# Converting streamed weight chunks to the hi/lo float32r pair two at a time on ScalarE and VectorE

A Trainium2 kernel in raw Bass, reviewed for correctness before it was run.

## The reference

~~~python
import jax, jax.numpy as jnp
from jax import lax
import numpy as np
D_MODEL = 2048
BATCH = 1
SEQ = 256
DEPTH = 2
CHUNK = 64
N_MIXERS = 2
N_A = (DEPTH + N_MIXERS - 1) // N_MIXERS
N_B = DEPTH // N_MIXERS
NORM_EPS = 1e-6
SGU_BLOCK = 128
SGU_WIDTH = 2 * D_MODEL
SGU_GROUPS = 16
SGU_GROUP_DIM = SGU_WIDTH // SGU_GROUPS
MLA_HEADS = 16
Q_LORA_RANK = 448
KV_LORA_RANK = 512
QK_NOPE_DIM = 128
QK_ROPE_DIM = 64
V_HEAD_DIM = 128
MLA_WIDTH = MLA_HEADS * V_HEAD_DIM
ROPE_THETA = 10000.0
Q_BLOCK = 128
def rms_norm(x, g):
    xf = x.astype(jnp.float32)
    y = xf * lax.rsqrt(jnp.mean(xf * xf, axis=-1, keepdims=True) + NORM_EPS)
    return (y * g.astype(jnp.float32)).astype(x.dtype)
def layer_norm(x, g):
    xf = x.astype(jnp.float32)
    mu = jnp.mean(xf, axis=-1, keepdims=True)
    var = jnp.mean(jnp.square(xf - mu), axis=-1, keepdims=True)
    return ((xf - mu) * lax.rsqrt(var + NORM_EPS) * g.astype(jnp.float32)).astype(x.dtype)
def apply_rope(x, cos, sin):
    xf = x.astype(jnp.float32)
    x1, x2 = jnp.split(xf, 2, axis=-1)
    return jnp.concatenate([x1 * cos - x2 * sin, x1 * sin + x2 * cos], axis=-1).astype(x.dtype)
def sgu_mixer(h, w_in, norm_g, w_s, b_s, w_out):
    B, S, _ = h.shape
    u, v, z = jnp.split(h @ w_in, 3, axis=-1)
    u = jax.nn.gelu(u, approximate=False)
    v = layer_norm(jax.nn.gelu(v, approximate=False), norm_g)
    t_chunk = jnp.arange(SGU_BLOCK) // CHUNK
    mask = (t_chunk[None, :] <= t_chunk[:, None]).astype(w_s.dtype)
    w = w_s * mask[None]
    vb = v.reshape(B, S // SGU_BLOCK, SGU_BLOCK, SGU_GROUPS, SGU_GROUP_DIM)
    vm = jnp.einsum('gts,bnsgc->bntgc', w, vb) + b_s.T[:, :, None]
    y = u * vm.reshape(B, S, SGU_WIDTH) * jax.nn.silu(z)
    return y @ w_out
def chunk_causal_attention(q_nope, q_rope, k_nope, k_rope, v):
    B, S, H, _ = q_nope.shape
    nqb = S // Q_BLOCK
    scale = (QK_NOPE_DIM + QK_ROPE_DIM) ** -0.5
    k_chunk = jnp.arange(S) // CHUNK
    def to_blocks(t):
        return jnp.moveaxis(t.reshape(B, nqb, Q_BLOCK, *t.shape[2:]), 1, 0)
    def one_block(args):
        idx, qn, qr = args
        s = (jnp.einsum('bqhd,bkhd->bhqk', qn, k_nope)
             + jnp.einsum('bqhd,bkd->bhqk', qr, k_rope)).astype(jnp.float32) * scale
        q_chunk = (idx * Q_BLOCK + jnp.arange(Q_BLOCK)) // CHUNK
        mask = k_chunk[None, :] <= q_chunk[:, None]
        p = jax.nn.softmax(jnp.where(mask, s, -1e30), axis=-1).astype(v.dtype)
        return jnp.einsum('bhqk,bkhd->bqhd', p, v)
    out = lax.map(one_block, (jnp.arange(nqb), to_blocks(q_nope), to_blocks(q_rope)))
    return jnp.moveaxis(out, 0, 1).reshape(B, S, H, V_HEAD_DIM)
def mla_mixer(h, w_in, q_norm_g, kv_norm_g, w_uq, w_ukv, w_out):
    B, S, _ = h.shape
    o1 = Q_LORA_RANK
    o2 = o1 + KV_LORA_RANK
    o3 = o2 + QK_ROPE_DIM
    cq, ckv, k_rope, z = jnp.split(h @ w_in, [o1, o2, o3], axis=-1)
    q = (rms_norm(cq, q_norm_g) @ w_uq).reshape(B, S, MLA_HEADS, QK_NOPE_DIM + QK_ROPE_DIM)
    kv = (rms_norm(ckv, kv_norm_g) @ w_ukv).reshape(B, S, MLA_HEADS, QK_NOPE_DIM + V_HEAD_DIM)
    q_nope, q_rope = q[..., :QK_NOPE_DIM], q[..., QK_NOPE_DIM:]
    k_nope, v = kv[..., :QK_NOPE_DIM], kv[..., QK_NOPE_DIM:]
    pos = jnp.arange(S, dtype=jnp.float32)
    inv_freq = ROPE_THETA ** (-jnp.arange(0, QK_ROPE_DIM, 2, dtype=jnp.float32) / QK_ROPE_DIM)
    ang = pos[:, None] * inv_freq[None, :]
    cos, sin = jnp.cos(ang), jnp.sin(ang)
    q_rope = apply_rope(q_rope, cos[:, None, :], sin[:, None, :])
    k_rope = apply_rope(k_rope, cos, sin)
    o = chunk_causal_attention(q_nope, q_rope, k_nope, k_rope, v)
    y = o.reshape(B, S, MLA_WIDTH) * jax.nn.silu(z)
    return y @ w_out
def first_inputs(seed: int = 0) -> dict:
    key = jax.random.key(seed)
    ks = jax.random.split(key, 17)
    f32 = jnp.float32
    D = D_MODEL
    def nrm(k, shape, s):
        return jax.random.normal(k, shape, f32) * s
    def gain(k, shape):
        return 1.0 + 0.05 * jax.random.normal(k, shape, f32)
    mla_in_cols = Q_LORA_RANK + KV_LORA_RANK + QK_ROPE_DIM + MLA_WIDTH
    return {
        'x': nrm(ks[0], (BATCH, SEQ, D), 1.0),
        'c': nrm(ks[1], (BATCH, D), 1.0),
        'ada_w': nrm(ks[2], (DEPTH, D, 3 * D), 0.5 * D ** -0.5),
        'ada_b': nrm(ks[3], (DEPTH, 3 * D), 0.01),
        'pre_g': gain(ks[4], (DEPTH, D)),
        'post_g': gain(ks[5], (DEPTH, D)),
        'sgu_w_in': nrm(ks[6], (N_A, D, 3 * SGU_WIDTH), D ** -0.5),
        'sgu_norm_g': gain(ks[7], (N_A, SGU_WIDTH)),
        'sgu_w_s': nrm(ks[8], (N_A, SGU_GROUPS, SGU_BLOCK, SGU_BLOCK), SGU_BLOCK ** -0.5),
        'sgu_b_s': gain(ks[9], (N_A, SGU_GROUPS, SGU_BLOCK)),
        'sgu_w_out': nrm(ks[10], (N_A, SGU_WIDTH, D), SGU_WIDTH ** -0.5),
        'mla_w_in': nrm(ks[11], (N_B, D, mla_in_cols), D ** -0.5),
        'mla_q_norm_g': gain(ks[12], (N_B, Q_LORA_RANK)),
        'mla_kv_norm_g': gain(ks[13], (N_B, KV_LORA_RANK)),
        'mla_w_uq': nrm(ks[14], (N_B, Q_LORA_RANK, MLA_HEADS * (QK_NOPE_DIM + QK_ROPE_DIM)), Q_LORA_RANK ** -0.5),
        'mla_w_ukv': nrm(ks[15], (N_B, KV_LORA_RANK, MLA_HEADS * (QK_NOPE_DIM + V_HEAD_DIM)), KV_LORA_RANK ** -0.5),
        'mla_w_out': nrm(ks[16], (N_B, MLA_WIDTH, D), MLA_WIDTH ** -0.5),
    }
def first_block(x, c, ada_w, ada_b, pre_g, post_g, sgu_w_in, sgu_norm_g, sgu_w_s, sgu_b_s, sgu_w_out,
              mla_w_in, mla_q_norm_g, mla_kv_norm_g, mla_w_uq, mla_w_ukv, mla_w_out):
    cond = jax.nn.silu(c)
    for i in range(DEPTH):
        mod = cond @ ada_w[i] + ada_b[i]
        shift, scale, gate = jnp.split(mod, 3, axis=-1)
        h = rms_norm(x, pre_g[i]) * (1 + scale[:, None, :]) + shift[:, None, :]
        j = i // N_MIXERS
        if i % N_MIXERS == 0:
            y = sgu_mixer(h, sgu_w_in[j], sgu_norm_g[j], sgu_w_s[j], sgu_b_s[j], sgu_w_out[j])
        else:
            y = mla_mixer(h, mla_w_in[j], mla_q_norm_g[j], mla_kv_norm_g[j], mla_w_uq[j], mla_w_ukv[j], mla_w_out[j])
        x = x + gate[:, None, :] * rms_norm(y, post_g[i])
    return x
DEPTH_2 = 1
HG_HEADS = 8
HG_KDIM = 128
HG_VDIM = 128
HG_QF = HG_HEADS * HG_KDIM
HG_WIDTH = HG_HEADS * HG_VDIM
HG_CHUNK = 64
AT_HEADS = 16
AT_KV_HEADS = 2
AT_HEAD_DIM = 64
AT_GROUP = AT_HEADS // AT_KV_HEADS
AT_WIDTH = AT_HEADS * AT_HEAD_DIM
AT_KV_WIDTH = AT_KV_HEADS * AT_HEAD_DIM
WINDOW = 128
BLOCK = 128
D_FF = 4 * D_MODEL
EPS = 1e-6
SPLIT_SIZES = (HG_QF, HG_QF, HG_WIDTH, HG_WIDTH, AT_WIDTH, AT_KV_WIDTH, AT_KV_WIDTH, D_MODEL, D_MODEL)
D_IN = sum(SPLIT_SIZES)
def rmsnorm(x, g):
    xf = x.astype(jnp.float32)
    y = xf * lax.rsqrt(jnp.mean(xf * xf, axis=-1, keepdims=True) + EPS)
    return (y * g.astype(jnp.float32)).astype(x.dtype)
def alibi_slopes(n):
    return jnp.asarray(2.0 ** (-8.0 * (np.arange(n, dtype=np.float32) + 1.0) / n), dtype=jnp.float32)
def hgrn2(q, f_logit, i, lb):
    bsz, t_len, _ = q.shape
    n_chunks = t_len // HG_CHUNK
    c = HG_CHUNK
    lb = lb.astype(jnp.float32)
    qf = jax.nn.silu(q.astype(jnp.float32))
    fg = lb + (1.0 - lb) * jax.nn.sigmoid(f_logit.astype(jnp.float32))
    kf = 1.0 - fg
    logf = jnp.log(fg)
    def chunks(a, d):
        return a.reshape(bsz, n_chunks, c, HG_HEADS, d).transpose(0, 1, 3, 2, 4)
    q_c = chunks(qf, HG_KDIM)
    k_c = chunks(kf, HG_KDIM)
    g_c = chunks(logf, HG_KDIM)
    v_c = chunks(i.astype(jnp.float32), HG_VDIM)
    cum = jnp.cumsum(g_c, axis=3)
    ref = cum[:, :, :, c // 2 - 1:c // 2]
    a = jnp.einsum('bnhck,bnhsk->bnhcs', q_c * jnp.exp(cum - ref), k_c * jnp.exp(ref - cum))
    causal = jnp.tril(jnp.ones((c, c), dtype=bool))
    a = jnp.where(causal, a, 0.0)
    o_intra = jnp.einsum('bnhcs,bnhsv->bnhcv', a, v_c)
    last = cum[:, :, :, -1:]
    q_out = q_c * jnp.exp(cum)
    k_state = k_c * jnp.exp(last - cum)
    decay_last = jnp.exp(last[:, :, :, 0, :])
    def step(state, xs):
        qo, ks, vs, dl = xs
        o = jnp.einsum('bhck,bhkv->bhcv', qo, state)
        state = dl[..., None] * state + jnp.einsum('bhck,bhcv->bhkv', ks, vs)
        return state, o
    xs = (jnp.moveaxis(q_out, 1, 0), jnp.moveaxis(k_state, 1, 0),
          jnp.moveaxis(v_c, 1, 0), jnp.moveaxis(decay_last, 1, 0))
    s0 = jnp.zeros((bsz, HG_HEADS, HG_KDIM, HG_VDIM), jnp.float32)
    _, o_inter = lax.scan(step, s0, xs)
    o = o_intra + jnp.moveaxis(o_inter, 0, 1)
    return o.transpose(0, 1, 3, 2, 4).reshape(bsz, t_len, HG_HEADS, HG_VDIM)
def swa_sinks(q, k, v, sinks):
    bsz, t_len = q.shape[0], q.shape[1]
    nb = t_len // BLOCK
    qb = q.reshape(bsz, nb, BLOCK, AT_KV_HEADS, AT_GROUP, AT_HEAD_DIM)
    pad = jnp.zeros((bsz, BLOCK, AT_KV_HEADS, AT_HEAD_DIM), k.dtype)
    def band(a):
        ap = jnp.concatenate([pad, a], axis=1).reshape(bsz, nb + 1, BLOCK, AT_KV_HEADS, AT_HEAD_DIM)
        return jnp.concatenate([ap[:, :-1], ap[:, 1:]], axis=2)
    kb = band(k)
    vb = band(v)
    scale = AT_HEAD_DIM ** -0.5
    s = jnp.einsum('bnqhgd,bnkhd->bnhgqk', qb, kb).astype(jnp.float32) * scale
    qi = jnp.arange(BLOCK)[:, None]
    kj = jnp.arange(2 * BLOCK)[None, :]
    dist = qi + BLOCK - kj
    in_band = (dist >= 0) & (dist < WINDOW)
    blk = jnp.arange(nb)[:, None, None]
    valid = in_band[None] & ((blk > 0) | (kj[None] >= BLOCK))
    slopes = alibi_slopes(AT_HEADS)
    bias = -slopes[:, None, None] * dist.astype(jnp.float32)[None]
    s = s + bias.reshape(AT_KV_HEADS, AT_GROUP, BLOCK, 2 * BLOCK)[None, None]
    s = jnp.where(valid[None, :, None, None], s, -jnp.inf)
    sink = sinks.astype(jnp.float32).reshape(AT_KV_HEADS, AT_GROUP)[None, None, :, :, None, None]
    m = jnp.maximum(jnp.max(s, axis=-1, keepdims=True), sink)
    p = jnp.exp(s - m)
    p = p / (jnp.sum(p, axis=-1, keepdims=True) + jnp.exp(sink - m))
    o = jnp.einsum('bnhgqk,bnkhd->bnqhgd', p.astype(v.dtype), vb)
    return o.reshape(bsz, t_len, AT_WIDTH)
def second_inputs(seed: int = 0) -> dict:
    key = jax.random.key(seed)
    ks = jax.random.split(key, 14)
    f32 = jnp.float32
    L = DEPTH_2
    return {
        "x": jax.random.normal(ks[0], (BATCH, SEQ, D_MODEL), f32),
        "norm_mix": 1.0 + 0.1 * jax.random.normal(ks[1], (L, D_MODEL), f32),
        "w_in": jax.random.normal(ks[2], (L, D_MODEL, D_IN), f32) * D_MODEL ** -0.5,
        "lb_logits": 0.5 * jax.random.normal(ks[3], (L, HG_QF), f32),
        "hg_norm": 1.0 + 0.1 * jax.random.normal(ks[4], (L, HG_VDIM), f32),
        "q_norm": 1.0 + 0.1 * jax.random.normal(ks[5], (L, AT_HEAD_DIM), f32),
        "k_norm": 1.0 + 0.1 * jax.random.normal(ks[6], (L, AT_HEAD_DIM), f32),
        "sinks": 0.5 * jax.random.normal(ks[7], (L, AT_HEADS), f32),
        "w_hg_out": jax.random.normal(ks[8], (L, HG_WIDTH, D_MODEL), f32) * HG_WIDTH ** -0.5,
        "w_at_out": jax.random.normal(ks[9], (L, AT_WIDTH, D_MODEL), f32) * AT_WIDTH ** -0.5,
        "w_out": jax.random.normal(ks[10], (L, D_MODEL, D_MODEL), f32) * D_MODEL ** -0.5,
        "norm_ffn": 1.0 + 0.1 * jax.random.normal(ks[11], (L, D_MODEL), f32),
        "w_up": jax.random.normal(ks[12], (L, D_MODEL, D_FF), f32) * D_MODEL ** -0.5,
        "w_down": jax.random.normal(ks[13], (L, D_FF, D_MODEL), f32) * (0.5 * D_FF ** -0.5),
    }
def second_block(x, norm_mix, w_in, lb_logits, hg_norm, q_norm, k_norm, sinks,
              w_hg_out, w_at_out, w_out, norm_ffn, w_up, w_down):
    bsz, t_len, _ = x.shape
    lbp = jax.nn.softmax(lb_logits.astype(jnp.float32), axis=0)
    lower_bounds = jnp.cumsum(lbp, axis=0) - lbp[0:1]
    offsets = [int(v) for v in np.cumsum(SPLIT_SIZES)[:-1]]
    for l in range(DEPTH_2):
        h = rmsnorm(x, norm_mix[l])
        z = h @ w_in[l]
        hq, hf, hi, hgate, aq, ak, av, g_hg, g_at = jnp.split(z, offsets, axis=-1)
        o_hg = hgrn2(hq, hf, hi, lower_bounds[l]).astype(x.dtype)
        o_hg = rmsnorm(o_hg, hg_norm[l]) * jax.nn.silu(hgate.reshape(bsz, t_len, HG_HEADS, HG_VDIM))
        y_hg = o_hg.reshape(bsz, t_len, HG_WIDTH) @ w_hg_out[l]
        qa = rmsnorm(aq.reshape(bsz, t_len, AT_HEADS, AT_HEAD_DIM), q_norm[l])
        ka = rmsnorm(ak.reshape(bsz, t_len, AT_KV_HEADS, AT_HEAD_DIM), k_norm[l])
        va = av.reshape(bsz, t_len, AT_KV_HEADS, AT_HEAD_DIM)
        y_at = swa_sinks(qa, ka, va, sinks[l]) @ w_at_out[l]
        mixed = jax.nn.sigmoid(g_hg) * y_hg + jax.nn.sigmoid(g_at) * y_at
        x = x + mixed @ w_out[l]
        h2 = rmsnorm(x, norm_ffn[l])
        x = x + jnp.square(jax.nn.relu(h2 @ w_up[l])) @ w_down[l]
    return x
def setup_inputs(seed=0):
    out = dict(first_inputs(seed))
    for name, value in second_inputs(seed + 1).items():
        if name != "x":
            out[name + "_2"] = value
    return out
def reference(
    x, c, ada_w, ada_b, pre_g, post_g, sgu_w_in, sgu_norm_g, sgu_w_s, sgu_b_s, sgu_w_out,
    mla_w_in, mla_q_norm_g, mla_kv_norm_g, mla_w_uq, mla_w_ukv, mla_w_out, norm_mix_2, w_in_2,
    lb_logits_2, hg_norm_2, q_norm_2, k_norm_2, sinks_2, w_hg_out_2, w_at_out_2, w_out_2,
    norm_ffn_2, w_up_2, w_down_2,
):
    x = first_block(
        x, c, ada_w, ada_b, pre_g, post_g, sgu_w_in, sgu_norm_g, sgu_w_s, sgu_b_s, sgu_w_out,
        mla_w_in, mla_q_norm_g, mla_kv_norm_g, mla_w_uq, mla_w_ukv, mla_w_out,
    )
    return second_block(
        x, norm_mix_2, w_in_2, lb_logits_2, hg_norm_2, q_norm_2, k_norm_2, sinks_2, w_hg_out_2,
        w_at_out_2, w_out_2, norm_ffn_2, w_up_2, w_down_2,
    )
_drawn_inputs = setup_inputs
def setup_inputs(seed=0):
    import zlib
    import numpy as np
    out = dict(_drawn_inputs(seed))
    spreads = {}
    factors = {'ada_b': 2.765,
     'sgu_norm_g': 5.411,
     'sgu_b_s': 4.506,
     'mla_q_norm_g': 7.779,
     'mla_kv_norm_g': 3.465,
     'q_norm_2': 3.831,
     'k_norm_2': 5.216,
     'sinks_2': 27.317}
    for name, (base, spread) in spreads.items():
        noise = np.random.default_rng([zlib.crc32(name.encode()), seed]).standard_normal(out[name].shape)
        drawn = base * np.exp(spread * noise) if base else spread * noise
        out[name] = __import__('jax').numpy.asarray(drawn.astype(out[name].dtype))
    for name, factor in factors.items():
        out[name] = (out[name] * factor).astype(out[name].dtype)
    return out
~~~

## The kernel before

This version passed the check below.

Parts that the change does not touch are left out, as marked.

~~~python
from contextlib import ExitStack, contextmanager
import concourse.bass as bass
import numpy as np
from concourse import mybir
ALU = mybir.AluOpType
ACT = mybir.ActivationFunctionType
F32 = mybir.dt.float32
F32R = mybir.dt.float32r
BF16 = mybir.dt.bfloat16
U32 = mybir.dt.uint32
AX = mybir.AxisListType.X
P = 128
T = 2
S = 256
D = 2048
KT = D // P
W2 = 4096
NB = 512
EPS = 1e-6
RAWS = 4
CHUNKS = 4
CW = 1024
AHEAD = 3
LAND = 80
MLA_SCALE = (128 + 64) ** -0.5
NEG = -1e30
QK_HEADS = ((16, 18), (0, 8), (8, 16))
C_ID, C_TRI, C_ROPE, C_MASK, C_DIST, C_SLOPE, C_END = 0, 128, 256, 512, 896, 1280, 1296
A_C, A_PRE, A_POST, A_MIX, A_FFN, A_KVG, A_ROWS = 0, 16, 48, 80, 96, 112, 116
B_ADA, B_BS, B_QG, B_ROWS = 0, 96, 112, 116
def constants():
    c = np.zeros((P, C_END), np.float32)
    i = np.arange(P)
    c[:, C_ID:C_ID + P] = np.eye(P)
    c[:, C_TRI:C_TRI + P] = (i[:, None] // 64 == i[None, :] // 64) & (i[:, None] <= i[None, :])
    freq = np.float32(10000.0) ** (-np.arange(0, 64, 2, dtype=np.float32) / np.float32(64))
    ang = freq[:, None] * np.arange(S, dtype=np.float32)[None, :]
    c[0:64, C_ROPE:C_ROPE + S] = np.concatenate([np.cos(ang)] * 2)
    c[64:128, C_ROPE:C_ROPE + S] = np.concatenate([-np.sin(ang), np.sin(ang)])
    late = (i[:, None] < 64) & (i[None, :] >= 64)
    c[:, C_MASK:C_MASK + P][late] = NEG
    c[:, C_MASK + 2 * P:C_MASK + 3 * P][late] = NEG
    here = (i[:, None] - i[None, :]).astype(np.float32)
    far = np.float32(1e33)
    c[:, C_DIST:C_DIST + P] = np.where(here >= 0, here, far)
    c[:, C_DIST + P:C_DIST + 2 * P] = np.where(here < 0, here + P, far)
    c[:, C_DIST + 2 * P:C_DIST + 3 * P] = np.where(here >= 0, here, far)
    c[:, C_SLOPE:C_SLOPE + 16] = -(2.0 ** (-8.0 * (np.arange(16, dtype=np.float32) + 1.0) / 16))
    return c
class Count:
    def __init__(self, base=0):
        self.base, self.each, self.turn = base, 0, None
    def at(self, more=0):
        v = self.base + more
        return v if self.turn is None else self.turn * self.each + v
class Counts:
    def __init__(self):
        self.by = {k: Count() for k in ("raw", "chunk", "acc", "stg", "tg", "ada", "nrm", "dv", "ac", "po", "head", "swa", "hg", "sq", "kept", "bsq", "sums")}
        self.raw, self.chunk, self.acc, self.stg, self.tg, self.ada, self.nrm, self.dv, self.ac, self.po, self.head, self.swa, self.hg, self.sq, self.kept, self.bsq, self.sums = self.by.values()
@contextmanager
def turns(eng, n, n_turns, **each):
    start = {k: c.base for k, c in n.by.items()}
    with eng.Fori(0, n_turns) as i:
        for k, c in n.by.items():
            c.each, c.turn = each.get(k, 0), i
        yield i
    wrong = {k: c.base - start[k] for k, c in n.by.items() if c.base - start[k] != c.each and not (k == "raw" and c.base == start[k])}
    assert not wrong, wrong
    for k, c in n.by.items():
        c.turn, c.base = None, start[k] + n_turns * c.each
ADA_HEAD = 8
PHASES, PHASE_W, PHASE_A = 4, 12, 8
FIRST = PHASES * PHASE_W
MIXED, HEADS_W = 128, 137
PARTIAL = 2 * 3 * PHASE_W
STAGED = PARTIAL + 2 * 59
BEFORE_FFN = STAGED - 8 * 8
LAST_BANKS = 0
SPATIAL = (0, 4, 1, 5, 2, 6, 3, 7)
HEADS = 16
HEADS_C = 2 * HEADS_W
def slot_chunks(h):
    group_ends = h % 4 == 3
    q = [("q", h + 1)]
    if h == HEADS - 1:
        return [("z", 2 * h + 1)]
    if group_ends:
        g = h // 4 + 1
        return [("k", 2 * g), ("k", 2 * g + 1)] + q + [("z", 2 * h + 1), ("v", 2 * g), ("v", 2 * g + 1), ("z", 2 * h + 2)]
    return q + [("z", 2 * h + 1), ("z", 2 * h + 2)]
def head_chunks():
    chunks = [("k", 0), ("k", 1), ("v", 0), ("v", 1), ("q", 0), ("z", 0)]
    for h in range(HEADS):
        chunks += slot_chunks(h)
    return chunks
PIECES = ((0, 0), (0, 1), (1, 0), (1, 1), (0, 2), (1, 2), (0, 3), (1, 3))
PAIRS = tuple((t, p) for t in range(2) for p in range(4)) + tuple((t, p) for p in range(4, 8) for t in range(2))
TILE_PAIRS = tuple((t, p) for t in range(2) for p in range(8))
def turned_place(k):
    return k + 8 if k < 8 else k - 4 if k < 12 else k - 12
def raw_of(chunk):
    g = chunk // 2
    if g < FIRST:
        j = g % PHASE_W
        return ADA_HEAD + g // PHASE_W * (PHASE_W + PHASE_A) + j + min(j, PHASE_A)
    return ADA_HEAD + PHASES * PHASE_A + g + (min(g, MIXED) - FIRST) // 2 + min(max(g - HEADS_W, 0), 32) // 2 + (g == MIXED - 1)
def build(nc, d, out):
    ctx = ExitStack()
    with ctx:
        def sb(name, shape, dt=F32):
            return ctx.enter_context(nc.sbuf_tensor(name, shape, dt))
        def sem(name):
            return ctx.enter_context(nc.semaphore(name))
# ... lines 114 to 126 left out
        agg, nmr = sb("agg", [P, 2 * T]), sb("nmr", [P, T])
        tick = sb("tick", [P, RAWS + 1])
        a_hi = ctx.enter_context(nc.sbuf_tensor("a_hi", [P, KT, S], F32R, align_bytes=2 * CW))
        a_lo = ctx.enter_context(nc.sbuf_tensor("a_lo", [P, KT, S], F32R, align_bytes=2 * CW))
        hi = ctx.enter_context(nc.sbuf_tensor("hi", [P, CHUNKS, CW], F32R, align_bytes=2 * CW))
        lo = ctx.enter_context(nc.sbuf_tensor("lo", [P, CHUNKS, CW], F32R, align_bytes=2 * CW))
        x = sb("x", [P, T, D])
        v = sb("v", [P, T, W2])
        y = sb("y", [P, T, D])
        raw = sb("raw", [P, RAWS, 2 * CW])
        stage = sb("stage", [P, T, NB])
        tf = sb("tf", [P, 2, NB])
        acc, acc_s, acc_b = sb("acc", [P, NB]), sb("acc_s", [P, NB]), sb("acc_b", [P, NB])
        with nc.sbuf_tensor("ws", [P, 16, P], F32) as ws, nc.sbuf_tensor("wt", [P, 16, P], F32) as wt, \
                nc.sbuf_tensor("gain", [P, W2], F32) as gain:
            xt = gain[:, :].rearrange("p (k s) -> p k s", k=KT)
        with ExitStack() as over:
            def ov(name, shape):
                return over.enter_context(nc.sbuf_tensor(name, shape, F32))
# ... lines 146 to 153 left out
            h_junk = over.enter_context(nc.sbuf_tensor("h_junk", [P, T, P], BF16))
# ... lines 155 to 161 left out
        b_hi = ctx.enter_context(nc.sbuf_tensor("b_hi", [P, KT, S], F32R, align_bytes=2 * CW))
        b_lo = ctx.enter_context(nc.sbuf_tensor("b_lo", [P, KT, S], F32R, align_bytes=2 * CW))
# ... lines 164 to 181 left out
        ps = ctx.enter_context(nc.psum_tensor("ps", [P, 8, NB], F32))
# ... lines 183 to 212 left out
        def kslab(w, r, col, width=NB, kts=4):
            return w.rearrange("(k p) n -> p k n", p=P)[:, kts * r:kts * (r + 1), bass.ds(col, width)]
        def load(sp, n, *parts):
            k = n.raw.base % RAWS
            sp.wait_ge(raw_free, n.raw.at(1))
            for place, source, adds in parts:
                sp.dma_start(place(raw[:, k, :]), source).then_inc(landed[k], adds)
            n.raw.base += 1
        def whole(kts=4, width=NB):
            return lambda s: s[:, 0:kts * width].rearrange("p (k n) -> p k n", k=kts)
        def sp_block(sp, n, w, col, k0=0, slabs=4, ada=None, half=0):
            for g in range(slabs):
# ... lines 225 to 227 left out
        def sp_pairs(sp, n, w, col, n_turns, k0=0, slabs=4, ada=None):
            per = 8 * slabs // 4 + (4 if ada is not None else 0)
            with turns(sp, n, n_turns, raw=per) as i:
                for b in range(2):
                    a = None if ada is None else (ada[0], i * NB + ada[1])
                    sp_block(sp, n, w, i * (2 * NB) + (col + b * NB), k0, slabs, a, b)
        @block.sync
        def _(sp):
# ... lines 236 to 283 left out
            def head_parts(kind, i, e):
                if kind == "q":
                    place = lambda c0, c1: lambda s: s[0:112, e * CW:(e + 1) * CW].rearrange("p (k n) -> p k n", k=4)[:, :, c0:c1]
                    q0 = i * 192
                    return [(place(0, 192), uq[:, :, q0:q0 + 192]), (place(192, 224), uq[:, :, q0 + 160:q0 + 192]),
                            (place(224, 256), uq[:, :, q0 + 128:q0 + 160])]
                if kind == "z":
                    k0, col = i % 8 * 2, 1024 + i // 8 * NB
                    return [(lambda s: s[:, e * CW:(e + 1) * CW].rearrange("p (k n) -> p k n", k=2), wk[:, k0:k0 + 2, col:col + NB])]
                col, k0 = i // 2 * 1024, i % 2 * 2
                c0 = 0 if kind == "k" else P
                return [(lambda s, k=k: s[:, e * CW + k * NB:e * CW + (k + 1) * NB].rearrange("p (j n) -> p j n", j=4),
                         ukv[:, k0 + k, col:col + 1024].rearrange("p (j n) -> p j n", n=256)[:, :, c0:c0 + P]) for k in range(2)]
            chunks = head_chunks()
            for r in range(len(chunks) // 2):
                parts = [p for e in range(2) for p in head_parts(*chunks[2 * r + e], e)]
                adds = [LAND - 16 * (len(parts) - 1)] + [16] * (len(parts) - 1)
                load(sp, n, *((place, source, add) for (place, source), add in zip(parts, adds)))
                if r % 2:
                    load(sp, n, (whole(), kslab(ada1, r // 2 % 4, (8 + r // 8) * NB), LAND))
            sp_pairs(sp, n, d["mla_w_out"][0], 0, 2)
            w = d["w_in_2"][0]
            for g in range(2):
                load(sp, n, (whole(8, 256), kslab(w, g, 5120, 256, 8), LAND))
            for b in range(2):
                sp_block(sp, n, w, 4096 + b * NB)
            wg = w.rearrange("(k p) n -> p k n", p=P)
            for half in range(2):
                with turns(sp, n, 4, raw=8) as i:
                    for g in range(4):
                        c0 = i * P + half * 512
                        load(sp, n, *((lambda s, q=q: whole()(s)[:, :, q * P:(q + 1) * P],
                                       wg[:, 4 * g:4 * g + 4, bass.ds(c0 + q * 1024, P)], LAND - 48 if q == 3 else 16) for q in range(4)))
                    sp_block(sp, n, w, i * NB + (5376 + half * D))
            for b in range(4):
                for m in ("w_hg_out_2", "w_at_out_2"):
                    sp_block(sp, n, d[m][0], b * NB, slabs=2)
            sp_pairs(sp, n, d["w_out_2"][0], 0, 2)
            for c in range(5):
                if c < 4:
                    sp_pairs(sp, n, d["w_up_2"][0], c * D, 2)
                if c:
                    sp_pairs(sp, n, d["w_down_2"][0], 0, 2, k0=4 * (c - 1))
            o = out.rearrange("b (t p) n -> p (b t) n", p=P)
            for b in range(3):
                sp.wait_ge(stage_free, 2 + STAGED - 8 + 2 * (b + 1))
                sp.dma_start(o[:, :, b * NB:(b + 1) * NB], x[:, :, b * NB:(b + 1) * NB]).then_inc(stored, 16)
            for t, at in ((0, slice(D - NB, D)), (1, slice(D - NB, D - NB // 2))):
                sp.wait_ge(x_done, t + 1)
                sp.dma_start(o[:, t, at], x[:, t, at]).then_inc(stored, 16)
            sp.wait_ge(stored, 6 * 16)
        def hi_next(act, n, ahead=AHEAD):
            q = n.chunk.base + ahead
            r = raw_of(q)
            here = LAND * (r // RAWS + 1)
            if n.raw.turn is not None:
                here = n.raw.turn * (LAND // RAWS * n.raw.each) + here
            act.wait_ge(landed[r % RAWS], here)
            act.wait_ge(chunk_used, n.chunk.at(ahead + 1))
            nc.scalar.activation(hi[:, q % CHUNKS, :], raw[:, r % RAWS, q % 2 * CW:(q % 2 + 1) * CW],
                                 ACT.Copy).then_inc(hi_ready, 1)
        def act_steps(act, n, k, last=False):
            for s in range(k):
                if not last or s < k - AHEAD:
                    hi_next(act, n)
                n.chunk.base += 1
        def act_result(act, n, dst, func=ACT.Copy, aset=None, width=NB, normed=False):
            act.wait_ge(chunk_used, n.chunk.at(CHUNKS))
            if normed:
                act.wait_ge(n_rstd, n.nrm.base)
            for t in range(T):
                s = n.acc.base // 2 % 2 if aset is None else aset
                if dst is None:
                    act.wait_ge(stage_free, n.stg.at(t + 1))
                to = stage[:, t, :] if dst is None else dst(t)
                nc.scalar.activation(to, ps[:, 2 * s + t, 0:width], func, scale=rstd[:, t:t + 1] if normed else 1.0).then_inc(acc_free, 1)
            n.acc.base += 2
            if dst is None:
                n.stg.base += 2
        def mla_out(act, h):
            act.wait_ge(m_pv, 1 + h + 1)
            act.wait_ge(m_rcp, h + 1)
            for t in range(T):
                nc.scalar.activation(v[:, t, D + h * P:D + (h + 1) * P], ps[:, 5, t * P:(t + 1) * P], ACT.Copy,
                                     scale=m_rec[:, t:t + 1]).then_inc(m_out, 1)
        def act_pairs(act, n, n_turns, dst, func=ACT.Copy, raws=8, last=False):
            add = dict(raw=raws, chunk=16, acc=4, stg=0 if dst else 4)
            with turns(act, n, n_turns, **add) as i:
                for b in range(2):
                    act_steps(act, n, 8)
                    act_result(act, n, (lambda t: dst(i, b, t)) if dst else None, func)
        def act_blocks_turning(act, n, dst_hi, func, dst=None, normed=False, evicted=4):
            for b in range(4):
                for e, steps in enumerate((3, 3)):
                    act_steps(act, n, steps)
                    g = 2 * b + e
                    act_split(act, n, 1, dst_hi[:, 2 * g:2 * g + 2, :], fresh=(g > 0))
                act_steps(act, n, 2)
                if b == evicted:
                    n.acc.base += 2
                    break
                act_result(act, n, (lambda t: dst(b, t)) if dst else None, func, normed=normed)
        def act_block_squares(act, n, src, b):
            act.wait_ge(stage_free, 2 + n.stg.base)
            for t in range(T):
                act.wait_ge(block_sq, n.bsq.at(1))
# ... lines 390 to 392 left out
        def act_pairs_squared(act, n, dst, src, raws=8):
            with turns(act, n, 2, raw=raws, chunk=16, acc=4, stg=0 if dst else 4, bsq=4) as i:
                for b in range(2):
                    cols = bass.ds(i * (2 * NB) + b * NB, NB)
# ... lines 397 to 431 left out
        def act_split(act, n, groups, dst, w=P, scale=None, modulated=False, fresh=False, bank=4):
            for g in range(groups):
# ... lines 434 to 440 left out
                if g == 0 and not fresh:
                    act.wait_ge(chunk_used, n.chunk.base + CHUNKS)
                if scale is None:
                    ins = nc.scalar.activation(dst[0:w, 2 * g:2 * g + 2, :], source.rearrange("p (k s) -> p k s", k=2), ACT.Copy)
                else:
                    for e in range(2):
                        ins = nc.scalar.activation(dst[0:w, 2 * g + e, :], source[:, e * S:(e + 1) * S], ACT.Copy, scale=scale(2 * g + e))
                ins.then_inc(t_hi, 1)
                n.tg.base += 1
# ... lines 450 to 464 left out
        def act_pair(act, n, i, t, p, layer, rounds_only=False):
            act.wait_ge(t_turned, n.tg.base + 1)
            to = slice(t * P, (t + 1) * P)
            for e in range(0 if rounds_only else 2):
                k, bank = 2 * p + e, ps[:, 4 + i % 4, e * P:(e + 1) * P]
                if layer is None:
                    ins = nc.scalar.activation(a_hi[:, k, to], bank, ACT.Copy, scale=va[:, A_MIX + k:A_MIX + k + 1])
                else:
                    if i >= 4 and e == 0:
# ... lines 474 to 485 left out
        def _(act):
# ... lines 487 to 495 left out
            for t in range(T):
                nc.scalar.activation(y[:, t, :], x[:, t, :], ACT.Copy, scale=rstd[:, t:t + 1]).then_inc(n_out, 1)
            for g in range(8):
                act.wait_ge(t_turned, g + 1)
                nc.scalar.activation(xt[:, 2 * g:2 * g + 2, :], ps[:, 3 + g % 2, :].rearrange("p (k s) -> p k s", k=2), ACT.Copy).then_inc(xt_kept, 1)
            def modulated(p):
                act.wait_ge(scales, p + 1)
# ... lines 503 to 591 left out
            for b in range(4):
                act_x_square(act, n, 0, b, b + 1)
            act.wait_ge(chunk_used, n.chunk.base + 2 + CHUNKS)
            act_tile_square(act, n, 1, 1)
            n.acc.base += 2
# ... lines 597 to 629 left out
            def keys_kept():
                act.wait_ge(chunk_used, n.chunk.base + 1 + CHUNKS)
                for e in range(2):
                    nc.scalar.activation(m_kn[:, e * NB:(e + 1) * NB], ps[:, e, :], ACT.Copy).then_inc(m_kn_kept, 1)
            def values_kept(g):
                act.wait_ge(m_pv, 1 + 4 * g)
                for t in range(T):
                    nc.scalar.activation(m_v[:, t, :], ps[:, t, :], ACT.Copy).then_inc(m_v_kept, 1)
            def query_kept():
                nc.scalar.activation(m_qn, ps[:, 4, 0:S], ACT.Copy).then_inc(m_qn_kept, 1)
            def exped(h):
                act.wait_ge(m_maxed, h + 1)
# ... lines 642 to 652 left out
            act_steps(act, n, 2)
            act.wait_ge(chunk_used, n.chunk.base + CHUNKS)
            values_kept(0)
            act_steps(act, n, 2)
# ... lines 657 to 708 left out
            for b in range(4):
                act_x_square(act, n, 0, b, 8 + b + 1)
            act.wait_ge(chunk_used, n.chunk.base + 2 + CHUNKS)
            act_tile_square(act, n, 1, banks)
            n.acc.base += 2
# ... lines 714 to 738 left out
            for g in range(2):
# ... lines 740 to 743 left out
                act_result(act, n, lambda t: y[:, t, g * NB:(g + 1) * NB])
            def mixed_turn(half, i, first=False, last=False):
                for e in range(2):
                    act_steps(act, n, 2)
# ... lines 748 to 757 left out
                    for t in range(T):
                        nc.scalar.activation(y[:, t, bass.ds(i * P + (1024 + half * 512 + e * 64), 64)],
                                             ps[:, 6, t * 64:(t + 1) * 64], ACT.Copy, scale=w_rec[:, t:t + 1]).then_inc(w_out, 1)
                    n.swa.base += 1
                act.wait_ge(chunk_used, n.chunk.at(CHUNKS))
                s2 = n.acc.base // 2 % 2 * 2
                part = lambda q: ps[:, s2:s2 + 2, q * P:(q + 1) * P]
# ... lines 765 to 767 left out
                nc.scalar.activation(h_gate[:, :, :], part(3), ACT.Silu).then_inc(h_in, 1)
                nc.scalar.activation(h_v[:, :, :], part(2), ACT.Copy).then_inc(acc_free, 2)
                n.acc.base += 2
                act.wait_ge(h_fg, n.hg.at(1))
                nc.scalar.activation(h_g[:, :, :], h_f[:, :, :], ACT.Ln).then_inc(h_log, 1)
                act_steps(act, n, 2)
                act.wait_ge(h_turned, n.hg.at(1))
                nc.scalar.activation(h_cum[:, :], ps[:, 5, 0:S], ACT.Copy).then_inc(h_cumk, 1)
                act.wait_ge(h_diff, n.hg.at(1))
                nc.scalar.activation(h_e[:, 0, :], h_d[:, 0, :], ACT.Exp).then_inc(h_exp, 1)
# ... lines 778 to 781 left out
                act.wait_ge(h_amm, n.hg.at(1))
                nc.scalar.activation(h_kt[:, :, :], ps[:, 7, 0:S].rearrange("p (t c) -> p t c", t=T), ACT.Copy).then_inc(h_ktk, 1)
                act_steps(act, n, 2)
                act.wait_ge(h_om, n.hg.at(1))
# ... lines 786 to 790 left out
                n.hg.base += 1
                if first:
                    head_roots(2)
                if last:
# ... lines 795 to 797 left out
                act_result(act, n, lambda t: v[:, t, bass.ds(i * NB + half * D, NB)], ACT.Sigmoid)
            mixed_turn(0, 0, first=True)
            with turns(act, n, 3, raw=8, chunk=16, acc=4, swa=2, hg=1) as i:
                mixed_turn(0, i + 1)
            with turns(act, n, 3, raw=8, chunk=16, acc=4, swa=2, hg=1) as i:
                mixed_turn(1, i)
            mixed_turn(1, 3, last=True)
# ... lines 805 to 819 left out
                    act_steps(act, n, 1)
                else:
                    act_steps(act, n, 4)
                act_result(act, n, None)
            for b in range(4):
                if b:
                    act_steps(act, n, 3)
                    gained(2 * b - 2)
                    act_block_squares(act, n, x, b - 1)
                    act_steps(act, n, 3)
                    gained(2 * b - 1)
                    act_steps(act, n, 2)
                else:
                    act_steps(act, n, 4)
                    mixed(6)
                    act_steps(act, n, 1)
                    mixed(7)
                    act_steps(act, n, 3)
                act_result(act, n, None)
            act_steps(act, n, 4)
            gained(6)
            act_steps(act, n, 1)
            gained(7)
            act_block_squares(act, n, x, 3)
            act_root(act, n)
            act_steps(act, n, 3)
            act_result(act, n, None, ACT.Relu, normed=True)
            for b in range(3):
                act_steps(act, n, 8)
                act_result(act, n, None, ACT.Relu, normed=True)
            for c in range(3):
                act_blocks_turning(act, n, a_hi, ACT.Relu, normed=True)
                if c < 2:
                    act_pairs(act, n, 2, None)
            act_blocks_turning(act, n, b_hi, ACT.Copy)
            for b in range(4):
                act_steps(act, n, 8, last=(b == 3))
                if b < 3:
                    act_result(act, n, None)
            assert n.stg.base == STAGED - 2
            act.wait_ge(x_done, 3)
            last = slice(D - NB // 2, D)
            act.dma_start(out.rearrange("b (t p) n -> p (b t) n", p=P)[:, 1, last], x[:, 1, last]).then_inc(stored, 16)
        def lo_next(dve, n, ahead=AHEAD):
            q = n.chunk.base + ahead
            r = raw_of(q)
            dve.wait_ge(hi_ready, n.chunk.at(ahead + 1))
            nc.vector.tensor_tensor(lo[:, q % CHUNKS, :], raw[:, r % RAWS, q % 2 * CW:(q % 2 + 1) * CW],
                                    hi[:, q % CHUNKS, :].bitcast(F32), ALU.subtract).then_inc(lo_ready, 1)
            if q % 2:
                raw_done(dve, n)
        def raw_done(dve, n):
            k = n.raw.base % RAWS
            nc.vector.memset(tick[:, k:k + 1], 0.0).then_inc(raw_free, 1)
            n.raw.base += 1
        def then(dve, n, ins):
            ins.then_inc(dv_step, 1)
            n.dv.base += 1
            dve.wait_ge(dv_step, n.dv.at())
        def ada_sum(dve, n, a, out=acc, chains=(ps[:, 6, :], acc_b[:, :])):
            k = n.raw.base % RAWS
            here = LAND * (n.raw.base // RAWS + 1)
            if n.raw.turn is not None:
                here = n.raw.turn * (LAND // RAWS * n.raw.each) + here
            dve.wait_ge(landed[k], here)
            for j in range(4):
                w, c = raw[:, k, j * NB:(j + 1) * NB], cond[:, 4 * a + j:4 * a + j + 1]
                to = chains[j % 2]
                if a or j >= 2:
                    dve.wait_ge(dv_step, n.dv.at(-1))
                    ins = nc.vector.scalar_tensor_tensor(out=out[:, :] if a == j == 3 else to, in0=w, scalar=c, in1=to, op0=ALU.mult, op1=ALU.add)
                else:
                    if n.sums.base:
                        dve.wait_ge(ada_acc, n.sums.at())
                    ins = nc.vector.tensor_scalar(to, w, c, None, ALU.mult)
                ins.then_inc(dv_step, 1)
                n.dv.base += 1
            if a == 3:
                dve.wait_ge(dv_step, n.dv.at())
                nc.vector.tensor_tensor(out[:, :], chains[0], out[:, :], ALU.add).then_inc(ada_acc, 1)
                n.sums.base += 1
            raw_done(dve, n)
        def ada_keep(dve, n, layer, col, bank=7, at=0):
            dve.wait_ge(ada_summed, n.ada.at(1))
            nc.vector.tensor_copy(mod[:, layer, bass.ds(col, 4)], ps[:, bank, at:at + 4]).then_inc(ada_kept, 1)
            n.ada.base += 1
        def dve_steps(dve, n, k, last=False, ada=False):
            for s in range(k):
                if not last or s < k - AHEAD:
                    lo_next(dve, n)
                if ada and n.chunk.base % 4 == 0:
                    ada_sum(dve, n, n.chunk.base // 4 % 4)
                n.chunk.base += 1
        def dve_root(dve, n, width):
# ... lines 914 to 927 left out
        def dve_split(dve, n, groups, hi_to, lo_to, w=P, scale=None, bank0=4):
            for g in range(groups):
# ... lines 930 to 932 left out
                if scale is None:
                    ins = nc.vector.tensor_tensor(lo_to[0:w, k:k + 2, :], bank.rearrange("p (k s) -> p k s", k=2),
                                                  hi_to[0:w, k:k + 2, :].bitcast(F32), ALU.subtract)
                else:
                    for e in range(2):
                        ins = nc.vector.scalar_tensor_tensor(out=lo_to[0:w, k + e, :], in0=bank[:, e * S:(e + 1) * S], scalar=scale(k + e),
                                                             in1=hi_to[0:w, k + e, :].bitcast(F32), op0=ALU.mult, op1=ALU.subtract)
                ins.then_inc(t_lo, 1)
                n.tg.base += 1
        def dve_split_modulated(dve, n, groups, hi_to, lo_to, scale, shift):
            def rest(g):
                dve.wait_ge(t_hi, g + 1)
                k = 2 * (g - first)
                nc.vector.tensor_tensor(lo_to[:, k:k + 2, :], tf[:, g % 2, :].rearrange("p (k s) -> p k s", k=2),
                                        hi_to[:, k:k + 2, :].bitcast(F32), ALU.subtract).then_inc(t_lo, 1)
            first = n.tg.base
            for g in range(first, first + groups):
                dve.wait_ge(t_turned, g + 1)
                if g >= 2:
                    dve.wait_ge(t_lo, g - 1)
                for e in range(2):
                    k = 2 * (g - first) + e
                    ins = nc.vector.tensor_scalar(tf[:, g % 2, e * S:(e + 1) * S], ps[:, 4 + g % 2, e * S:(e + 1) * S],
                                                  scale(k), shift(k), ALU.mult, ALU.add)
                ins.then_inc(t_kept, 1)
                n.kept.base += 1
                if g > first:
                    rest(g - 1)
            rest(first + groups - 1)
            n.tg.base += groups
        def dve_pairs(dve, n, n_turns, raws=8, stats=None, ada=None):
            add = dict(raw=raws, chunk=16, acc=4, ada=1 if ada else 0, dv=16 if ada else 0, sums=1 if ada else 0)
            with turns(dve, n, n_turns, **add) as i:
                for b in range(2):
# ... lines 967 to 1044 left out
        def _(dve):
# ... lines 1046 to 1072 left out
            def split(p):
                n.kept.base += 2
                for g in range(2 * p, 2 * p + 2):
                    dve.wait_ge(t_hi, g + 1)
                    nc.vector.tensor_tensor(a_lo[:, 2 * g:2 * g + 2, :], tf[:, g % 2, :].rearrange("p (k s) -> p k s", k=2),
                                            a_hi[:, 2 * g:2 * g + 2, :].bitcast(F32), ALU.subtract).then_inc(t_lo, 1)
                    n.tg.base += 1
            def stats(j):
# ... lines 1081 to 1248 left out
            def ada_due():
                done = n.chunk.base + AHEAD - HEADS_C
                if done % 4 == 0:
                    ada_sum(dve, n, done // 4 % 4 - 1 if done % 16 else 3, acc, (acc_s[:, :], acc_b[:, :]))
            dve.wait_ge(chunk_used, n.chunk.base + CHUNKS)
            rotate(6, 0, m_kr[0:64], kr_kept)
            dve_steps(dve, n, 1)
# ... lines 1256 to 1317 left out
            then(dve, n, nc.vector.tensor_scalar(rows[:, 128:192], rows[:, 128:192], 0.125, None, ALU.mult))
            nc.vector.tensor_tensor(oml, lb, lb, ALU.subtract).then_inc(lb_diff, 1)
            dve_steps(dve, n, 5)
            dve.wait_ge(lb_exp, 1)
# ... lines 1322 to 1388 left out
            def head_norms(k):
# ... lines 1390 to 1405 left out
                ins.then_inc(q_normed, 1)
            def heads_kept(first, last):
                for g in range(first, last):
                    dve.wait_ge(q_turned, g + 1)
# ... lines 1410 to 1427 left out
            queries = n.acc.base + 4
            def mixed_turn(half, i, first=False, last=False):
                for e in range(2):
                    dve_steps(dve, n, 1)
# ... lines 1432 to 1544 left out
            for t, c0, c1 in ((0, 0, NB), (1, 0, NB // 2), (1, NB // 2, NB)):
                if t == 0:
                    dve.wait_ge(half_done, 3)
                else:
                    dve.wait_ge(chunk_used, n.chunk.base + CHUNKS)
                at = slice(D - NB + c0, D - NB + c1)
                nc.vector.tensor_tensor(x[:, t, at], x[:, t, at], ps[:, banks + t, c0:c1], ALU.add).then_inc(x_done, 1)
# ... lines 1552 to 1565 left out
        def _(pool):
# ... lines 1567 to 1639 left out
            for half in range(2):
                pool.wait_ge(q_kept, (3, 5)[half])
                with turns(pool, n, 4, swa=2, hg=1, po=1, acc=4) as i:
# ... lines 1643 to 1647 left out
                    pool.wait_ge(h_in, 3 * n.hg.at() + 1)
                    tt(h_f[:, :, :], h_f[:, :, :], wide(oml[:, cols]), ALU.mult).then_inc(po_step, 1)
                    n.po.base += 1
                    pool.wait_ge(po_step, n.po.at())
                    tt(h_f[:, :, :], h_f[:, :, :], wide(lb[:, cols]), ALU.add).then_inc(h_fg, 1)
                    pool.wait_ge(h_fg, n.hg.at(1))
                    tt(h_k[:, :, :], ones[:, :].unsqueeze(1).broadcast_to([P, T, P]), h_f[:, :, :], ALU.subtract).then_inc(h_kf, 1)
                    pool.wait_ge(h_in, 3 * n.hg.at() + 3)
                    tt(h_gate[:, :, :], h_gate[:, :, :], wide(rows[:, 0:P]), ALU.mult).then_inc(h_gn, 1)
                    n.hg.base += 1
                    n.acc.base += 4
# ... lines 1659 to 1674 left out
        def three(out_, x_hi, x_lo, w_hi, w_lo, start, stop, weights_first=False):
# ... lines 1676 to 1682 left out
            return mm(out_, x_lo, w_hi, start=False, stop=stop)
        def pe_chunk(pe, n, x2, s, k0, kts, width, first, last):
            c = n.chunk.base % CHUNKS
            pe.wait_ge(hi_ready, n.chunk.at(1))
            for t in range(T):
                for j in range(kts):
                    w = slice(j * (CW // kts), j * (CW // kts) + width)
                    for x, begins in ((x2[0], first and j == 0), (x2[1], False)):
                        nc.tensor.matmul(ps[:, 2 * s + t, 0:width], x[:, k0 + j, t * P:(t + 1) * P], hi[:, c, w], start=begins, stop=False)
            pe.wait_ge(lo_ready, n.chunk.at(1))
            for t in range(T):
                for j in range(kts):
# ... lines 1695 to 1762 left out
        def pe_tile_chunk(pe, n, x2, s, k0, kts, width, t, ahead, begins, ends):
# ... lines 1764 to 1766 left out
            parts = [slice(j * (CW // kts), j * (CW // kts) + width) for j in range(kts)]
            pe.wait_ge(hi_ready, n.chunk.at(ahead + 1))
            for j, w in enumerate(parts):
                nc.tensor.matmul(out_, x2[0][:, k0 + j, rows_], hi[:, c, w], start=begins and j == 0, stop=False)
                nc.tensor.matmul(out_, x2[1][:, k0 + j, rows_], hi[:, c, w], start=False, stop=False)
            pe.wait_ge(lo_ready, n.chunk.at(ahead + 1))
            for j, w in enumerate(parts):
                ins = nc.tensor.matmul(out_, x2[0][:, k0 + j, rows_], lo[:, c, w], start=False, stop=ends and j == kts - 1)
# ... lines 1775 to 1804 left out
        def _(pe):
            n = Counts()
            mm = nc.tensor.matmul
            A, B = (a_hi, a_lo), (b_hi, b_lo)
# ... lines 1809 to 1905 left out
            for c in range(2):
                pe.wait_ge(lo_ready, n.chunk.at(1))
                k = n.chunk.base % CHUNKS
                for j in range(8):
# ... lines 1910 to 1914 left out
            def keys(g):
                pe.wait_ge(t_lo, n.tg.base)
                pe.wait_ge(m_v_kept, 2 * g)
                pe.wait_ge(lo_ready, n.chunk.at(2))
                c = n.chunk.base
                for j in range(4):
# ... lines 1921 to 1930 left out
            def query(h):
                pe.wait_ge(m_qn_kept, h)
                pe.wait_ge(m_roped, h)
                pe.wait_ge(lo_ready, n.chunk.at(1))
                c = n.chunk.base % CHUNKS
                for q, o in ((0, ps[:, 4, 0:S]), (P, ps[:, 4, S:2 * S])):
# ... lines 1937 to 2028 left out
            n.acc.base += 2
            def heads_turned(first, last):
                pe.wait_ge(q_normed, 2 if first == 0 else 3)
                for g in range(first, last):
                    for e in range(2):
# ... lines 2034 to 2164 left out
INPUTS = ["x", "c", "ada_w", "ada_b", "pre_g", "post_g", "sgu_w_in", "sgu_norm_g", "sgu_w_s", "sgu_b_s", "sgu_w_out",
# ... lines 2166 to 2168 left out
def kernel(**inputs):
# ... lines 2170 to 2176 left out
    for name, a in arrays.items():
        d[name[3:]] = nc.dram_tensor(name, a.shape, mybir.dt.from_np(a.dtype), kind="ExternalInput").ap()
    out = nc.dram_tensor("out", (1, S, D), F32, kind="ExternalOutput").ap()
# ... lines 2180 to 2183 left out
~~~

## The change

Each landed raw slot that `hi_next` reads holds two 1024-word weight chunks. ScalarE rounds each chunk into `hi`, and VectorE subtracts to form `lo`. The change converts both chunks of a slot with one 2048-wide instruction per engine and raises `hi_ready` and `lo_ready` by two, which halves the instruction count and the fixed per-instruction cost. The first two chunks (`SINGLES = 2`) stay single so that the matrix engine can start early.

~~~diff
--- before.py
+++ after.py
@@ -20,8 +20,9 @@
 RAWS = 4
 CHUNKS = 4
 CW = 1024
 AHEAD = 3
+SINGLES = 2
 LAND = 80
 MLA_SCALE = (128 + 64) ** -0.5
 NEG = -1e30
 QK_HEADS = ((16, 18), (0, 8), (8, 16))
@@ -333,16 +334,20 @@
                 sp.dma_start(o[:, t, at], x[:, t, at]).then_inc(stored, 16)
             sp.wait_ge(stored, 6 * 16)
         def hi_next(act, n, ahead=AHEAD):
             q = n.chunk.base + ahead
+            if q % 2 == 0 and q >= SINGLES:
+                return
+            wide = 1 if q < SINGLES else 2
             r = raw_of(q)
             here = LAND * (r // RAWS + 1)
             if n.raw.turn is not None:
                 here = n.raw.turn * (LAND // RAWS * n.raw.each) + here
             act.wait_ge(landed[r % RAWS], here)
             act.wait_ge(chunk_used, n.chunk.at(ahead + 1))
-            nc.scalar.activation(hi[:, q % CHUNKS, :], raw[:, r % RAWS, q % 2 * CW:(q % 2 + 1) * CW],
-                                 ACT.Copy).then_inc(hi_ready, 1)
+            first = (q - wide + 1) % CHUNKS
+            nc.scalar.activation(hi[:, first:first + wide, :].rearrange("p a b -> p (a b)"),
+                                 raw[:, r % RAWS, (q % 2 - wide + 1) * CW:(q % 2 + 1) * CW], ACT.Copy).then_inc(hi_ready, wide)
         def act_steps(act, n, k, last=False):
             for s in range(k):
                 if not last or s < k - AHEAD:
                     hi_next(act, n)
@@ -861,12 +866,17 @@
             last = slice(D - NB // 2, D)
             act.dma_start(out.rearrange("b (t p) n -> p (b t) n", p=P)[:, 1, last], x[:, 1, last]).then_inc(stored, 16)
         def lo_next(dve, n, ahead=AHEAD):
             q = n.chunk.base + ahead
+            if q % 2 == 0 and q >= SINGLES:
+                return
+            wide = 1 if q < SINGLES else 2
             r = raw_of(q)
             dve.wait_ge(hi_ready, n.chunk.at(ahead + 1))
-            nc.vector.tensor_tensor(lo[:, q % CHUNKS, :], raw[:, r % RAWS, q % 2 * CW:(q % 2 + 1) * CW],
-                                    hi[:, q % CHUNKS, :].bitcast(F32), ALU.subtract).then_inc(lo_ready, 1)
+            first = (q - wide + 1) % CHUNKS
+            flat = lambda a: a[:, first:first + wide, :].rearrange("p a b -> p (a b)")
+            nc.vector.tensor_tensor(flat(lo), raw[:, r % RAWS, (q % 2 - wide + 1) * CW:(q % 2 + 1) * CW],
+                                    flat(hi).bitcast(F32), ALU.subtract).then_inc(lo_ready, wide)
             if q % 2:
                 raw_done(dve, n)
         def raw_done(dve, n):
             k = n.raw.base % RAWS
~~~

## The check

The check is the build for the chip, then a run in the instruction-level simulator with its race detector on. The run must end, and the outputs must be finite and agree with the reference within bounds. The ways it can end:

A. it passes
B. a data race: two accesses to the same memory (SBUF, PSUM or DRAM) that nothing orders, a PSUM bank conflict among them
C. a semaphore race: a wait that different increments can meet, or an increment or clear that is not ordered with a wait and can change what the wait sees
D. deadlock or hang: instructions wait on each other for ever, whether the build finds the cycle, the simulator stops, or the run times out
E. NaN or inf turns up in an output or on the way
F. wrong values: finite, but they differ from the reference by more than the check allows
G. a read of memory that was never written or still holds another tile's data, or an access out of bounds
H. the build refuses the kernel: no space, an operand or instruction that the hardware rules do not allow, or a check of the builder such as low-precision accumulation
I. the chip stops the program with an error

## The review, before the run

**Indices.** For odd `q`, `q % 2 - wide + 1` is 0, so the raw slice is 0:2048. `first = (q - 1) % 4` is 0 or 2, so the pair never wraps the four-slot ring. `raw_of(q)` depends on `q // 2`, so both halves share one raw slot. With `wide = 1` the old slices return. Both flattened operands are contiguous.

**Start.** If the prologue primes chunks 0 to 2, then 0 and 1 are converted singly and 2 is skipped. Step 0 has `q = 3` and converts 2 and 3. No chunk is missed or done twice.

**End.** `last=True` with `k = 8` stops after s = 4, where q is the block start plus 7. That is odd for an even start, so the final pair is complete.

**Loops.** Visible bodies use 16 chunks per turn, so parity and ring slot hold on every trip. `q < SINGLES` cannot hold inside a loop when `ahead` is 3.

**Reuse of hi/lo.** The pair waits for `chunk_used >= q + 1`. `chunk_used` starts four ahead, so chunks through q-4 are released, which covers q-5 as well. VectorE waits for `hi_ready >= q + 1`, which only the +2 of this pair reaches. TensorE's wait for c+1 is met by the pair that contains c. `hi_ready` and `lo_ready` each still have one producer, and a compute increment of two already occurs in `then_inc(acc_free, 2)`.

**Raw slots.** `raw_done` still follows only odd q, after the subtraction. The order against `ada_sum`, which takes its slot from `n.raw.base`, is therefore unchanged. ScalarE's read is ordered before the reload through `hi_ready`.

**Lost slack.** At position b, ScalarE and VectorE formerly had chunks through b+2 converted. With b odd that still holds. With b even they now reach only b+1. A wait at an even position on a TensorE event that needs chunk b+2 would hang.
- `act_result` waits for chunks through b-1, which is safe.
- `keys_kept` needs chunk b, which is safe.
- `n.chunk.base + 2 + CHUNKS` before `act_tile_square` needs b+1, exactly the new limit.
- If the tile split covers the last three chunks of a phase ending at even E, TensorE needs E-1. The pair (E-2, E-1) is converted at step E-4 and waits only for E-5.
- A four-chunk split starting at even E-4 gets its last pair at step E-4, which waits for E-5. That also holds.
- `mixed(6)` at offset 4 needs group 6 turned, at the latest before chunk 6. That uses chunks through 5, and 5 is converted. `mixed(7)` at offset 5 has chunks through 7.
- `gained(6)` and `gained(7)` have the same offsets. The turns at offsets 3 and 6 also fit.
- `keys` uses two chunks. In later groups they start at odd relative position 15. Chunk 16 comes with 17 at step 14, which needs only chunk 13 released.

**Between ScalarE and VectorE.** VectorE at position d needs hi through d+1 (even) or d+2 (odd). ScalarE at the same position has exactly that, so neither blocks the other.

**Lost implicit order.** Odd steps no longer wait on `chunk_used` or `hi_ready`. Code that leaned on those waits would now race. The visible readers use named semaphores or an explicit `chunk_used` wait. `query_kept` has no wait in its body, so its hidden caller must supply one.

**Numerics.** The rounding and subtraction are the same per element. Every weight load shown fills the slot, apart from query chunks on 112 partitions, where the old code also read the remaining rows.

**Least trusted place.** The hidden phase starts, where `act_pair` walks `PAIRS` while TensorE may already consume the new phase's chunks. If ScalarE stays at even E through all pairs and TensorE needs E+2 before a late transpose, the kernel hangs. The visible transitions interleave single steps and stay within the new limit.

A 60%, B 9%, C 2%, D 24%, E 1%, F 2%, G 1%, H 1%, I 0%

Forecast: A

## The result

The version failed with a data race.

~~~text
PsumBankConflict: PSUM bank conflict (core 0): Activation READ(ps) and the earlier PE WRITE(ps) both use PSUM bank 4, partitions 0-31, and nothing orders them: the earlier instruction is PE instruction #3692 and engine Activation is only synchronized with PE instructions through #3674. Two engines may not access one 2048-byte PSUM bank within the same 32-partition quadrant at the same time, reads included and whether or not their bytes overlap (here partitions 0-127 on PE and 0-127 on Activation): the bank is one single-ported RAM per partition and the hardware does not arbitrate. On trn2 the NEFF runs to completion and NRT reports TRAINIUM_NC_ERROR_TYPE_PSUM_COLLISION (NRT_EXEC_COMPLETED_WITH_ERR, code 1004), a colliding read can return corrupted data and a colliding Activation or DVE write is mostly dropped; measured for every pairing of a PE write, an Activation read or write and a DVE read or write in one block, clean across quadrants and across banks. Order the two with a semaphore wait, or put them on different banks. (neuron-cc's scheduler fences such pairs, in a pass concourse does not run; Tile serializes the accesses to each PSUM bank.)
Prior Instruction I-13927 :  PE Matmult out=[dt.float32@ps_set+2304:[[4096, 128], [1, 256]]] in=[dt.float32r@b_hi_set+256:[[4096, 112], [1, 256]], dt.float32r@lo_set+2432:[[4096, 112], [1, 128]]] start_tensor_calc=False stop_tensor_calc=False tile_size=(128, 128) tile_position=(0, 0) 
Current Instruction I-3130 : ACT Activation out=[dt.float32@y_set:[[4096, 128], [1, 256]]] in=[dt.float32@ps_set+2048:[[4096, 128], [1, 256]], 0, 1, 0] func=ActivationFunctionType.Copy  update:S[m_qn_kept]++1
~~~

## The repair

A later version passed the same check. Against the failing version:

~~~diff
--- before.py
+++ after.py
@@ -329,27 +329,27 @@
             for b in range(3):
                 sp.wait_ge(stage_free, 2 + STAGED - 8 + 2 * (b + 1))
                 sp.dma_start(o[:, :, b * NB:(b + 1) * NB], x[:, :, b * NB:(b + 1) * NB]).then_inc(stored, 16)
             for t, at in ((0, slice(D - NB, D)), (1, slice(D - NB, D - NB // 2))):
                 sp.wait_ge(x_done, t + 1)
                 sp.dma_start(o[:, t, at], x[:, t, at]).then_inc(stored, 16)
             sp.wait_ge(stored, 6 * 16)
         def hi_next(act, n, ahead=AHEAD):
             q = n.chunk.base + ahead
+            act.wait_ge(chunk_used, n.chunk.at(ahead + 1))
             if q % 2 == 0 and q >= SINGLES:
                 return
             wide = 1 if q < SINGLES else 2
             r = raw_of(q)
             here = LAND * (r // RAWS + 1)
             if n.raw.turn is not None:
                 here = n.raw.turn * (LAND // RAWS * n.raw.each) + here
             act.wait_ge(landed[r % RAWS], here)
-            act.wait_ge(chunk_used, n.chunk.at(ahead + 1))
             first = (q - wide + 1) % CHUNKS
             nc.scalar.activation(hi[:, first:first + wide, :].rearrange("p a b -> p (a b)"),
                                  raw[:, r % RAWS, (q % 2 - wide + 1) * CW:(q % 2 + 1) * CW], ACT.Copy).then_inc(hi_ready, wide)
         def act_steps(act, n, k, last=False):
             for s in range(k):
                 if not last or s < k - AHEAD:
                     hi_next(act, n)
                 n.chunk.base += 1
         def act_result(act, n, dst, func=ACT.Copy, aset=None, width=NB, normed=False):
~~~

## Which parts matter

Each of these was run through the same check:

- only the part of the repair at lines 338 to 338 (from `if q % 2 == 0 and q >= SINGLES:`) of the failing version: passed the check
- only the part of the repair at lines 346 to 346 (from `act.wait_ge(chunk_used, n.chunk.at(ahead + 1))`) of the failing version: failed with a data race ("RaceCondition: Single-core race (core 0) / WRITE(hi) without proper synchronization with prior op READ(hi) which is DVE instruction #373, but this WRITE is only synchronized with DVE instructions through #372. / Prior Instruction I-5182 : DVE TensorTensor out=[dt.float32r@lo_set+2048:[[4096, 128], [1, 2048]]] in=[dt.float32@raw_set+2048:[[8192, 128], [1, 2048]], dt.float32@hi_set+2048:[[4096, 128], [1, 2048]]] op=AluOpType.subtract  update:S[lo_ready]+=2")

## Why

**The fault.** The skipped steps in `hi_next` lost more than a conversion. The new lines

`if q % 2 == 0 and q >= SINGLES:` / `return`

come before `act.wait_ge(chunk_used, n.chunk.at(ahead + 1))`. With `AHEAD = 3`, `q` is even whenever `n.chunk.base` is odd, so every odd position past the start at which `hi_next` is called loses that wait.

The wait did two jobs. It freed the `hi` slot about to be rewritten. It also told ScalarE that TensorE had finished every chunk before the current one. At base b it asks for b + 4, the same value as the explicit `act.wait_ge(chunk_used, n.chunk.base + CHUNKS)` elsewhere.

**The reader that relied on it.** `query_kept` is only `nc.scalar.activation(m_qn, ps[:, 4, 0:S], ACT.Copy).then_inc(m_qn_kept, 1)`. It has no wait of its own. This is the Activation in the message: it reads `ps_set+2048`, which is bank 4, and updates `m_qn_kept`.

**The prior instruction.** The PE write at `ps_set+2304` is bank 4, columns S to 2S: the second output in `for q, o in ((0, ps[:, 4, 0:S]), (P, ps[:, 4, S:2 * S]))`. Its weights at `lo_set+2432` are slot 2, column 384. That is the second 256-wide k piece, offset by P.

**Counting it out.** The heads phase starts at chunk `HEADS_C` = 274, and `head_chunks()` puts `("q", 0)` at index 4, chunk 278, slot 2.
- The key and value chunks are 274 to 277, and `values_kept(0)` follows a wait for all chunks before the current base. That base is taken to be 278 (some of the steps before it lie in lines left out), so ScalarE is level with chunk 277 there.
- The next `act_steps(act, n, 2)` runs at bases 278 and 279.
- Base 278 (`q` = 281) waits for 282, which adds nothing.
- Base 279 (`q` = 282) used to wait for 283, that is, for chunk 278 to be used. It now returns at once.

If the query copy follows, nothing orders it after `query(0)`. The numbers fit. The query loop would issue 2 × 4 × 3 = 24 matmuls. #3692 is 18 after #3674: 12 for the first output, then the sixth of the second output. In the order that ends with `mm(out_, w_lo, x_hi, ...)`, that is the lo-weight matmul of the second k piece, as printed.

**The repair.** It moves the `chunk_used` wait above the early return, so every call waits again with the value used before the change. The two-chunk conversions stay. The run of parts decides: adding the wait before the `if` (line 338) passes alone.

Deleting the old wait (line 346) is only tidying once the new one exists. Deleted alone, it fails with a race on `hi`, between a ScalarE write and the VectorE `TensorTensor` that reads `hi`. ScalarE learns that VectorE is done through `chunk_used`, because TensorE waits for `lo_ready` before it uses the lo half.

The moved wait cures the fault: it restores a real ordering on TensorE's progress and does not hide the conflict from the checker.

**Not settled.** The call to `query_kept` and the increment of `chunk_used` in `query` lie in lines left out. That the message belongs to head 0 is therefore an inference; `("q", 3)` at chunk 286 also uses slot 2 and an even chunk. Whether other readers leaned on the same wait is not shown. An explicit wait in `query_kept` alone was not run.

## On a chip

Yes, it could do harm. The Trainium skill's page "PSUM — Partial Sum Buffer" says a ScalarE read that meets a TensorE write in one bank and quadrant raises `PSUM_COLLISION` (status 1004) and mostly returns wrong data. By the message, ScalarE is ordered only after #3674, and by the count above the whole query comes later, so nothing stops the copy from also taking an unfinished query sum; whether the two overlap in a given run depends on timing, and no chip run is shown.

## The review in hindsight

The review found the cause and then let it go. Under "Lost implicit order" it wrote that code leaning on the dropped waits "would now race", and that "`query_kept` has no wait in its body, so its hidden caller must supply one." It then gave B 9% and forecast A.

The step that went wrong is taking the caller's wait on trust. The call site is left out, but the visible lines gave a strong sign. `values_kept(0)` most likely comes at base 278: by `HEADS_C` the first value chunks are 276 and 277, and the explicit `chunk_used` wait covers all chunks before the base. Then `act_steps(act, n, 2)` spans bases 278 and 279, and `head_chunks()` makes chunk 278 the first query. Before the change, the step at base 279 carried exactly the wait this copy needs, and the change removes it. `keys_kept` and `act_result` carry their own `chunk_used` waits and `query_kept` does not, which suggests it depended on the step.

The slack count for hangs was applied with care to many sites but was aimed at D. The same count, asking what ScalarE no longer knows at odd bases, would have pointed to B. The checks of slices, ring slots and increments of two agree with the repaired version, which keeps them and passes.

## What to carry to other kernels

When a change makes a step return early or merges two steps, list the waits that the skipped path used to perform and find every later instruction on that engine whose own waits do not cover the same event. A wait written to protect one buffer may be the only thing ordering an unrelated PSUM read. Check for each whether the wait must stay on the skipped path or the instruction needs its own, and look also at engines that wait on this one, since they may have inherited the ordering. Guard PSUM by bank and quadrant: here the copy read one half of a bank with nothing ordering it against TensorE's write to the other half.
